# A change to a kernel

A Trainium2 kernel in Tile for eight cores. Each change is traced through the code before it is run; then its result is given, and at the end why.

## The inputs

From the reference program:

~~~python
D_MODEL = 1024
BATCH = 1
SEQ = 512
DEPTH = 2
GRID_W = 64
CTX_LEN = 256
N_DIFF_HEADS = 6
DIFF_HEAD_DIM = 64
DIFF_V_DIM = 2 * DIFF_HEAD_DIM
N_FOURIER_GROUPS = 4
FOURIER_GROUP_DIM = 64
ATTN_QK_W = N_DIFF_HEADS * 2 * DIFF_HEAD_DIM
ATTN_V_W = N_DIFF_HEADS * DIFF_V_DIM
FOURIER_W = N_FOURIER_GROUPS * FOURIER_GROUP_DIM
EVEN_IN_W = 2 * ATTN_QK_W + ATTN_V_W + FOURIER_W
EVEN_MIX_W = ATTN_V_W + FOURIER_W
CONV_K = 3
N_EXPERTS = 16
EC_CAPACITY_FACTOR = 2
D_EXPERT = 1024
ROPE_BASE = 10000.0
Q_BLOCK = 128
EPS = 1e-6
N_EVEN = (DEPTH + 1) // 2
N_ODD = DEPTH // 2
kernel_name = 'hybrid_diffattn_fourier_shortconv_ecmoe_dit'
_drawn_inputs = setup_float32
def setup_float32(seed: int = 0) -> dict:
    key = jax.random.key(0)
    ks = jax.random.split(key, 24)
    def nrm(k, shape, s):
        return jax.random.normal(k, shape, jnp.float32) * s
    D = D_MODEL
    return {
        'x': nrm(ks[0], (BATCH, SEQ, D), 1.0),
        'c': nrm(ks[1], (BATCH, D), 1.0),
        'ctx': nrm(ks[2], (BATCH, CTX_LEN, D), 1.0),
        'c_ctx': nrm(ks[3], (D,), 1.0),
        'ada_w': nrm(ks[4], (DEPTH, D, 6 * D), 0.5 * D ** -0.5),
        'ada_b': nrm(ks[5], (DEPTH, 6 * D), 0.02),
        'norm_mix': 1.0 + nrm(ks[6], (DEPTH, D), 0.02),
        'norm_ffn': 1.0 + nrm(ks[7], (DEPTH, D), 0.02),
        'attn_w_in': nrm(ks[8], (N_EVEN, D, EVEN_IN_W), D ** -0.5),
        'attn_q_norm': 1.0 + nrm(ks[9], (N_EVEN, DIFF_HEAD_DIM), 0.02),
        'attn_k_norm': 1.0 + nrm(ks[10], (N_EVEN, DIFF_HEAD_DIM), 0.02),
        'lam_q1': nrm(ks[11], (N_EVEN, DIFF_HEAD_DIM), 0.1),
        'lam_k1': nrm(ks[12], (N_EVEN, DIFF_HEAD_DIM), 0.1),
        'lam_q2': nrm(ks[13], (N_EVEN, DIFF_HEAD_DIM), 0.1),
        'lam_k2': nrm(ks[14], (N_EVEN, DIFF_HEAD_DIM), 0.1),
        'attn_subln': 1.0 + nrm(ks[15], (N_EVEN, DIFF_V_DIM), 0.02),
        'attn_w_out': nrm(ks[16], (N_EVEN, EVEN_MIX_W, D), EVEN_MIX_W ** -0.5),
        'conv_w_in': nrm(ks[17], (N_ODD, D, 3 * D), D ** -0.5),
        'conv_w': nrm(ks[18], (N_ODD, CONV_K, D), CONV_K ** -0.5),
        'conv_w_out': nrm(ks[19], (N_ODD, D, D), D ** -0.5),
        'router_w': nrm(ks[20], (DEPTH, D, N_EXPERTS), D ** -0.5),
        'moe_w_gate': nrm(ks[21], (DEPTH, N_EXPERTS, D, D_EXPERT), D ** -0.5),
        'moe_w_up': nrm(ks[22], (DEPTH, N_EXPERTS, D, D_EXPERT), D ** -0.5),
        'moe_w_down': nrm(ks[23], (DEPTH, N_EXPERTS, D_EXPERT, D), D_EXPERT ** -0.5),
    }
def setup_float32(seed=0):
    import zlib
    import numpy as np
    out = dict(_drawn_inputs(seed))
    spreads = {}
    factors = {'norm_mix': 4.19,
     'norm_ffn': 6.275,
     'attn_q_norm': 8.0,
     'attn_k_norm': 8.0,
     'lam_k1': 6.627,
     'lam_q2': 7.221,
     'lam_k2': 8.0,
     'attn_subln': 8.0}
    for name, (base, spread) in spreads.items():
        noise = np.random.default_rng([zlib.crc32(name.encode()), seed]).standard_normal(out[name].shape)
        drawn = base * np.exp(spread * noise) if base else spread * noise
        out[name] = __import__('jax').numpy.asarray(drawn.astype(out[name].dtype))
    for name, factor in factors.items():
        out[name] = (out[name] * factor).astype(out[name].dtype)
    return out
def setup_inputs():
    return {k: jnp.asarray(v).astype(jnp.bfloat16) for k, v in setup_float32(0).items()}
~~~

## The kernel

This version passes the check below. Parts that the changes do not touch are left out, as marked.

~~~python
import numpy as np
from concourse import mybir
import concourse.bass as bass
F = mybir.dt
ACT = mybir.ActivationFunctionType
ALU = mybir.AluOpType
AX = mybir.AxisListType
GROUPS = [list(range(8))]
EPS = 1e-6
def input_shard_spec():
    a = ("core_a", "core_b", "hbm")
    return {
        "moe_w_gate": (None, a, None, None),
        "moe_w_up": (None, a, None, None),
        "moe_w_down": (None, a, None, None),
        "ada_w": (None, None, a),
        "ada_b": (None, a),
        "conv_w": (None, None, a),
    }
def _tables():
    p = np.arange(128)
    ident = np.eye(128, dtype=np.float32)
    block = (p[:, None] // 64 == p[None, :] // 64).astype(np.float32)
    inv = 10000.0 ** (-np.arange(16, dtype=np.float32) / 16)
    d = p % 64
    f = inv[d % 16]
    isrow = (d < 32).astype(np.float32)
    sign = np.where((p % 32) < 16, -1.0, 1.0).astype(np.float32)
    r8 = np.arange(8, dtype=np.float32)
    c64 = np.arange(64, dtype=np.float32)
    cr = np.cos(f[:, None] * r8) * isrow[:, None]
    cc = np.cos(f[:, None] * c64) * (1 - isrow)[:, None]
    sr = np.sin(f[:, None] * r8) * (isrow * sign)[:, None]
    sc = np.sin(f[:, None] * c64) * ((1 - isrow) * sign)[:, None]
    sel2 = np.stack([(p < 64), (p >= 64)], 1).astype(np.float32)
    iota = np.broadcast_to(np.arange(64, dtype=np.float32), (128, 64))
    masks = np.stack([p == 3, p == 1], 1).astype(np.float32)
    c32 = np.concatenate([ident, block, cr, cc, sr, sc, sel2, iota, masks], 1).astype(np.float32)
    t = np.arange(512)
    ang = 2 * np.pi * ((t[:, None] * t[None, :]) % 512) / 512
    dft = np.concatenate([np.cos(ang), np.sin(ang)], 1).astype(np.float16)
    dft = dft.reshape(4, 128, 1024).transpose(1, 0, 2)
    k = np.arange(64)
    a64 = 2 * np.pi * ((k[:, None] * k[None, :]) % 64) / 64
    t64 = np.zeros((8, 64, 64), np.float16)
    for r in range(8):
        j = (r % 2) * 32 + np.arange(32)
        t64[r, :, :32] = np.cos(a64[:, j])
        t64[r, :, 32:] = -np.sin(a64[:, j])
    return c32, np.ascontiguousarray(dft), t64
def kernel(tc, ins, outs):
    import contextlib
    nc = tc.nc
    c32_np, dft_np, t64_np = _tables()
    c32_d = nc.inline_tensor(c32_np, name="cst32")
    dft_d = nc.inline_tensor(dft_np, name="cstdft")
    t64_d = nc.inline_tensor(t64_np, name="cstt64")
    NC32 = c32_np.shape[1]
    V, S, P, T, Q = nc.vector, nc.scalar, nc.gpsimd, nc.tensor, nc.sync
    pid = nc.partition_id()
    es = contextlib.ExitStack()
    with es:
        cp = es.enter_context(tc.sbuf_pool(name="cp", bufs=1))
        wp = es.enter_context(tc.sbuf_pool(name="wp", bufs=1))
        ps = es.enter_context(tc.psum_pool(name="ps", bufs=1))
        def big(shape, dt, name):
            return ps.tile(shape, dt, name=name, tag="big", bufs=3)
        last = {}
        def chained(q, inst):
            prev = last.get(q)
            if prev is not None:
                tc.add_manual_dep(inst.ins, prev, mybir.DependencyInfo(mybir.DependencyClass.NoSync, mybir.DependencyReason.DATA))
            last[q] = inst.ins.name
            return inst
        def ld(out, in_):
            return chained("q", Q.dma_start(out=out, in_=in_))
        def sml(shape, dt, name):
            return ps.tile(shape, dt, name=name, tag="sml", bufs=2)
        def exchange(jobs, shared):
            with tc.collective(replica_groups=GROUPS, shared_outs=[s[:] for s in shared], sems=len(jobs)) as cc:
                for sem, (o, i, kw, acq) in zip(cc.sems, jobs):
                    inc = cc.remote_dma_broadcast_einops(o, i, remote_sem=sem, **kw)
                    cc.wait_inc(sem, inc, acquire=[acq])
        def col(ap, shape):
            return ap.unsqueeze(2).to_broadcast(shape)
        c32 = cp.tile([128, NC32], F.float32, name="c32")
        rows = cp.tile([32, 128], F.bfloat16, name="rows")
        rows2 = cp.tile([32, 128], F.bfloat16, name="rows2")
        ident_b = cp.tile([128, 128], F.bfloat16, name="ident_b")
        ident_h = cp.tile([128, 128], F.float16, name="ident_h")
        adaw = cp.tile([128, 8, 768], F.bfloat16, name="adaw", tag="adaw")
        adab = cp.tile([1, 2, 768], F.bfloat16, name="adab")
        asrc = ins["ada_w"][0].rearrange("(k p) f -> p k f", p=128)
        ld(rows[0:8], ins["c"][0].rearrange("(k p) -> k p", p=128))
        chained("act0", S.dma_start(out=rows[8:16], in_=ins["c_ctx"][:].rearrange("(k p) -> k p", p=128)))
        for n in range(4):
            ld(adaw[:, 2 * n:2 * n + 2], asrc[:, 2 * n:2 * n + 2])
        chained("act0", S.dma_start(out=rows[16:32], in_=ins["norm_mix"][:].rearrange("l (k p) -> (l k) p", p=128)))
        chained("act0", S.dma_start(out=adab[:], in_=ins["ada_b"][:].unsqueeze(0)))
        S.preload_act_table_set("natural_log_exp_and_others")
        at = tc.sbuf_pool(name="attn", bufs=1)
        A = at.__enter__()
        xs = A.tile([128, 6, 1024], F.bfloat16, name="xs", tag="T1")
        xsrc = ins["x"][0].rearrange("(i p) d -> p i d", p=128)
        ld(xs[:, 0:2], xsrc[:, 0:2])
        ld(xs[:, 2:4], xsrc[:, 2:4])
        win = A.tile([128, 8, 384], F.bfloat16, name="win", tag="T3")
        wf = A.tile([128, 8, 64], F.bfloat16, name="wf")
        t64 = A.tile([64, 64], F.float16, name="t64")
        xo = A.tile([64, 1024], F.bfloat16, name="xo")
        lamv = cp.tile([1, 4, 64], F.bfloat16, name="lamv")
        ident, block = c32[:, 0:128], c32[:, 128:256]
        o0 = 256
        cr, cc_, sr, sc_ = (c32[:, o0:o0 + 8], c32[:, o0 + 8:o0 + 72], c32[:, o0 + 72:o0 + 80], c32[:, o0 + 80:o0 + 144])
        sel2 = c32[:, o0 + 144:o0 + 146]
        iota = c32[:, o0 + 146:o0 + 210]
        mskn, msks = c32[0:4, o0 + 210:o0 + 211], c32[0:4, o0 + 211:o0 + 212]
        V.memset(rows2[:], 0.0)
        epsc = cp.tile([128, 1], F.float32, name="epsc")
        V.memset(epsc[:], EPS)
        idf = A.tile([128, 128], F.float32, name="idf", tag="nhi")
        P.iota(idf[:], pattern=[[1, 128]], base=0, channel_multiplier=-1, allow_small_or_imprecise_dtypes=True)
        V.tensor_scalar(ident_b[:], idf[:], 0.0, None, op0=ALU.is_equal)
        V.tensor_scalar(ident_h[:], idf[:], 0.0, None, op0=ALU.is_equal)
        mean_b = cp.tile([128, 128], F.bfloat16, name="mean_b")
        V.memset(mean_b[:], 1.0 / 1024)
        ones_h = cp.tile([128, 128], F.float16, name="ones_h")
        V.memset(ones_h[:], 1.0)
        onesr = cp.tile([1, 128], F.float32, name="onesr")
        V.memset(onesr[:], 1.0)
        ones4 = cp.tile([128, 4], F.float32, name="ones4")
        V.memset(ones4[:], 1.0)
        epsw = cp.tile([4, 128], F.bfloat16, name="epsw")
        V.memset(epsw[:], 0.25 * 64 * EPS)
        prm_ps = sml([128, 64], F.bfloat16, "prm_ps")
        T.transpose(prm_ps[:, 0:32], rows[:], ident_b[0:32, 0:32])
        prm = cp.tile([128, 64], F.float32, name="prm")
# ... lines 138 to 141 left out
        sl = cp.tile([128, 16], F.float32, name="sl")
# ... lines 143 to 146 left out
        cv = cp.tile([128, 4, 8], F.bfloat16, name="cv")
# ... lines 148 to 150 left out
        bsel = cp.tile([1, 4], F.bfloat16, name="bsel")
# ... lines 152 to 154 left out
        def ada(l, wt, nv):
            ad = sml([128, 6, 2 * nv], F.float32, "ad")
            for k in range(8):
                for j in range(6):
                    T.matmul(ad[:, j], lhsT=wt[:, k, j * 128:(j + 1) * 128], rhs=cv[:, 0:2 * nv, k], start=(k == 0 and j == 0), stop=False, skip_group_check=True)
            for j in range(6):
                T.matmul(ad[:, j], lhsT=adab[0:1, l, j * 128:(j + 1) * 128], rhs=bsel[:, 0:2 * nv], start=False, stop=True, skip_group_check=True)
            adl = cp.tile([128, 6, nv], F.float32, name=f"adl{l}")
            V.tensor_reduce(adl[:], ad[:].rearrange("p j (v h) -> p j v h", h=2), op=ALU.add, axis=AX.X)
            al = cp.tile([128, 8, 6, nv], F.float32, name=f"adall{l}")
            exchange([(al[:], adl[:], dict(repeat="R p j v -> S p R j v"), al[:])], [al])
            return al[:].rearrange("p R j v -> p (R j) v"), adl
# ... lines 167 to 169 left out
        def ld_win(n):
            ld(win[:, :, n * 128:(n + 1) * 128], wsrc[:, :, bass.ds(pid * 128 + n * 768, 128)])
# ... lines 172 to 186 left out
        dft = cp.tile([128, 4, 1024], F.float16, name="dft", tag="adaw")
        ld(dft[:], dft_d[:])
        wts = {}
        WN = ("moe_w_gate", "moe_w_up", "moe_w_down")
        def load_moe(l, j, nm, qs, pool, gate_src=None):
            if qs[0] == 0:
                wts[l, nm, j] = pool.tile([128, 8, 1024], F.bfloat16, name=f"w{nm}{l}{j}", tag=f"{nm}{j}", bufs=1)
            w = wts[l, nm, j]
            src = ins[nm][l, j].rearrange("(k p) f -> p k f", p=128)
            if gate_src is not None:
                V.tensor_copy(w[0:1, 2 * qs[0], 0:1], gate_src)
            for q in qs:
                ld(w[:, 2 * q:2 * q + 2], src[:, 2 * q:2 * q + 2])
        load_moe(0, 0, WN[0], range(4), wp)
        load_moe(0, 0, WN[1], range(4), wp)
        wo = cp.tile([128, 8, 1024], F.bfloat16, name="wo", tag="wo")
        ld(wo[:, 0:6], ins["attn_w_out"][0, 0:768].rearrange("(k p) f -> p k f", p=128))
        ld(wo[:, 6:8], ins["attn_w_out"][0, 768:1024].rearrange("(p u) f -> p u f", u=2))
        wrt = cp.tile([128, 2, 8, 16], F.bfloat16, name="wrt")
# ... lines 206 to 209 left out
        def chunk(a, c, v=0):
            return a[:, c * 8:(c + 1) * 8, v]
        ssq = A.tile([128, 6], F.float32, name="ssq")
        rsx = A.tile([128, 6], F.float32, name="rsx")
        nrx = A.tile([128, 6], F.float32, name="nrx")
        junk = A.tile([128, 1024], F.bfloat16, name="junk", tag="junk")
        xT = A.tile([128, 8, 768], F.bfloat16, name="xT", tag="T2")
        nrow4 = A.tile([4, 768], F.bfloat16, name="nrow4")
        n2row = A.tile([4, 768], F.bfloat16, name="n2row")
        nhi = A.tile([4, 768], F.bfloat16, name="nhi", tag="nhi")
        nps = big([128, 1024], F.float32, "nps")
        def token_stats(a, b):
            S.activation(ssq[:, a:b], ssq[:, a:b], ACT.Ln, scale=1.0 / 1024, bias=epsc[:])
            S.activation(nrx[:, a:b], ssq[:, a:b], ACT.Exp, scale=0.5)
            S.activation(rsx[:, a:b], ssq[:, a:b], ACT.Exp, scale=-0.5)
            for i in range(a, b):
                dg = A.tile([128, 128], F.float32, name="dg", tag="dg", bufs=2)
                V.tensor_scalar_mul(dg[:], ident_b[:], nrx[:, i:i + 1])
                T.matmul(nps[0:4, i * 128:(i + 1) * 128], lhsT=ones4[:], rhs=dg[:], start=True, stop=True)
            n = slice(a * 128, b * 128)
            V.tensor_copy(nhi[:, n], nps[0:4, n])
            V.scalar_tensor_tensor(nrow4[:, n], nhi[:, n], mskn, nps[0:4, n], op0=ALU.mult, op1=ALU.subtract)
            S.activation(n2row[:, n], nps[0:4, n], ACT.Square)
        for i in range(6):
            S.activation(junk[:], xs[:, i], ACT.Square, accum_out=ssq[:, i:i + 1])
            tp = sml([128, 8, 128], F.bfloat16, "tp")
            for k in range(8):
                T.transpose(tp[:, k], xs[:, i, k * 128:(k + 1) * 128], ident_b[:])
            V.tensor_copy(xT[:, :, i * 128:(i + 1) * 128], tp[:])
            if i == 3:
                token_stats(0, 4)
        token_stats(4, 6)
        def affine(src, l, c_sh, v, nm, which, mul=1.0):
            a = cp.tile([128, 8], F.float32, name=nm)
            V.tensor_scalar(a[:], chunk(src, c_sh + 1, v), 1.0, mul, op0=ALU.add, op1=ALU.mult)
            V.tensor_mul(a[:], a[:], which[:, l * 8:(l + 1) * 8])
            return a
        ax = affine(ad0, 0, 0, 0, "ax", nmix)
        ac = affine(ad0, 0, 0, 1, "ac", nmix)
        sh4 = A.tile([128, 2, 8, 4], F.bfloat16, name="sh4")
        for v in range(2):
            V.tensor_copy(sh4[:, v], col(chunk(ad0, 0, v), [128, 8, 4]))
            V.tensor_sub(sh4[:, v, :, 2], chunk(ad0, 0, v), sh4[:, v, :, 0])
        whi = A.tile([128, 8, 384], F.bfloat16, name="whi", tag="T4")
        wlo = A.tile([128, 8, 384], F.bfloat16, name="wlo", tag="T5")
        wvx = A.tile([128, 8, 192], F.float16, name="wvx")
        wvc = A.tile([128, 8, 128], F.float16, name="wvc")
        for k in range(8):
            S.mul(whi[:, k, 0:128], win[:, k, 128:256], ax[:, k:k + 1])
            V.scalar_tensor_tensor(wlo[:, k, 0:128], win[:, k, 128:256], ax[:, k:k + 1], whi[:, k, 0:128], op0=ALU.mult, op1=ALU.subtract)
        for k in range(8):
            S.mul(whi[:, k, 128:256], win[:, k, 0:128], ax[:, k:k + 1])
            V.scalar_tensor_tensor(wlo[:, k, 128:256], win[:, k, 0:128], ax[:, k:k + 1], whi[:, k, 128:256], op0=ALU.mult, op1=ALU.subtract)
        for k in range(8):
            S.mul(whi[:, k, 256:384], win[:, k, 128:256], ac[:, k:k + 1])
            V.scalar_tensor_tensor(wlo[:, k, 256:384], win[:, k, 128:256], ac[:, k:k + 1], whi[:, k, 256:384], op0=ALU.mult, op1=ALU.subtract)
        wfT = A.tile([64, 8, 128], F.bfloat16, name="wfT", tag="junk")
        tp = sml([64, 8, 128], F.bfloat16, "tpf")
        for k in range(8):
            T.transpose(tp[:, k], wf[:, k], ident_b[:])
        S.copy(wfT[:], tp[:])
        gp = sml([128, 8, 64], F.float32, "gp")
        for k in range(8):
            T.matmul(gp[:, k], lhsT=wfT[:, k], rhs=t64[:], start=True, stop=True)
        G = A.tile([128, 8, 64], F.float16, name="G")
        S.copy(G[:], gp[:])
        for k in range(8):
            P.tensor_scalar(wvx[:, k, 0:128], win[:, k, 256:384], ax[:, k:k + 1], None, op0=ALU.mult)
            P.tensor_scalar(wvx[:, k, 128:192], G[:, k], ax[:, k:k + 1], None, op0=ALU.mult)
        for k in range(8):
            P.tensor_scalar(wvc[:, k], win[:, k, 256:384], ac[:, k:k + 1], None, op0=ALU.mult)
        cosT = A.tile([128, 8, 64], F.float32, name="cosT")
        sinT = A.tile([128, 8, 64], F.float32, name="sinT")
# ... lines 283 to 285 left out
        t1_ = A.tile([128, 2, 1280], F.float32, name="qksq", tag="T1")
        qk, sq = t1_[:, 0], t1_[:, 1]
        srow4 = A.tile([4, 832], F.bfloat16, name="srow4")
        shi = A.tile([4, 832], F.bfloat16, name="shi", tag="nhi")
        kp = big([128, 1024], F.float32, "kp")
        qp = big([128, 512], F.float32, "qp")
        swp = big([128, 1024], F.float32, "swp")
        def proj(dst, n0, n, wc):
            for hl, w in ((0, whi), (1, wlo)):
                for k in range(8):
                    T.matmul(dst, lhsT=w[:, k, wc:wc + 128], rhs=xT[:, k, n0:n0 + n], start=(hl == 0 and k == 0), stop=False)
        def shift(dst, n0, n, s0):
            T.matmul(dst, lhsT=srow4[:, s0:s0 + 128], rhs=nrow4[:, n0:n0 + n], start=False, stop=True)
        def evac(a, n, src, g):
            S.mul(qk[:, a:a + n], src, g)
            S.activation(sq[:, a:a + n], src, ACT.Square)
        def srows(v, o, w0, w1):
            for k in range(8):
                T.matmul(swp[0:4, o:o + w1 - w0], lhsT=sh4[:, v, k], rhs=win[:, k, w0:w1], start=(k == 0), stop=(k == 7))
        def srows_out(a, b):
            S.copy(shi[:, a:b], swp[0:4, a:b])
            V.scalar_tensor_tensor(srow4[:, a:b], shi[:, a:b], msks, swp[0:4, a:b], op0=ALU.mult, op1=ALU.subtract)
        prm_p2 = sml([128, 32], F.bfloat16, "prm_p2")
        T.transpose(prm_p2[:], rows2[:], ident_b[0:32, 0:32])
        V.tensor_copy(prm[:, 32:54], prm_p2[:, 0:22])
        proj(kp[:, 0:512], 0, 512, 0)
        srows(0, 0, 0, 256)
        srows(1, 512, 128, 256)
        srows_out(0, 256)
        srows_out(512, 640)
        shift(kp[:, 0:512], 0, 512, 128)
        evac(0, 512, kp[:, 0:512], gk)
        proj(qp[:], 0, 512, 128)
        shift(qp[:], 0, 512, 0)
        evac(768, 512, qp[:], gq)
        ssk = big([128, 1024], F.float32, "ssk")
        def sums(a, n):
            T.matmul(ssk[:, a:a + n], lhsT=block, rhs=sq[:, a:a + n], start=True, stop=False)
            T.matmul(ssk[:, a:a + n], lhsT=epsw[:], rhs=n2row[:, a:a + n], start=False, stop=True)
        proj(kp[:, 512:768], 512, 256, 256)
        shift(kp[:, 512:768], 512, 256, 512)
        sums(0, 512)
        evac(512, 256, kp[:, 512:768], gk)
        srv = sml([4, 2, 192], F.float32, "srv")
        for k in range(8):
            T.matmul(srv[:, 0, 0:128], lhsT=sh4[:, 0, k], rhs=win[:, k, 256:384], start=(k == 0), stop=(k == 7))
        for k in range(8):
            T.matmul(srv[:, 0, 128:192], lhsT=sh4[:, 0, k], rhs=G[:, k], start=(k == 0), stop=(k == 7))
        for k in range(8):
            T.matmul(srv[:, 1, 0:128], lhsT=sh4[:, 1, k], rhs=win[:, k, 256:384], start=(k == 0), stop=(k == 7))
        for v, n, o in ((0, 192, 256), (1, 128, 640)):
            S.copy(shi[:, o:o + n], srv[:, v, 0:n])
            V.scalar_tensor_tensor(srow4[:, o:o + n], shi[:, o:o + n], msks, srv[:, v, 0:n], op0=ALU.mult, op1=ALU.subtract)
        sums(512, 256)
        rkf = A.tile([128, 2, 768], F.float32, name="rkf", tag="T3")
        rk, kf = rkf[:, 0], rkf[:, 1]
        for a, b in ((0, 512), (512, 768)):
            S.activation(rk[:, a:b], ssk[:, a:b], ACT.Ln, scale=1.0 / 64)
            S.activation(rk[:, a:b], rk[:, a:b], ACT.Exp, scale=-0.5)
        ssq_ps = ssk[:, 768:776].rearrange("p (a b) -> p a b", a=4)
        for i in range(4):
            T.matmul(ssq_ps[:, i], lhsT=sq[:, 768 + i * 128:768 + (i + 1) * 128], rhs=sel2, start=True, stop=False)
            T.matmul(ssq_ps[:, i], lhsT=n2row[:, i * 128:(i + 1) * 128], rhs=epsw[:, 0:2], start=False, stop=True)
        rq = A.tile([128, 4, 2], F.float32, name="rq")
        nrq = A.tile([128, 4, 2], F.float32, name="nrq")
        S.activation(rq[:], ssq_ps, ACT.Ln)
        S.activation(rq[:], rq[:], ACT.Exp, scale=-0.5)
        V.tensor_scalar(nrq[:], rq[:], -1.0, None, op0=ALU.mult)
        shuf = [(i + 16) % 32 for i in range(32)]
        rt = A.tile([128, 3, 512], F.float32, name="rt", tag="T4")
        khl = A.tile([128, 2, 768], F.float16, name="khl", tag="T5")
        qhl = A.tile([128, 2, 512], F.bfloat16, name="qhl")
        def rope(a, dst, tmp):
            V.stream_shuffle(tmp, qk[:, a:a + 512], shuf)
            P.tensor_mul(dst, qk[:, a:a + 512], cosT)
            V.tensor_mul(tmp, tmp, sinT)
            V.tensor_add(dst, dst, tmp)
        rope(0, kf[:, 0:512], rt[:, 0])
        V.tensor_mul(kf[:, 0:512], kf[:, 0:512], rk[:, 0:512])
        S.copy(khl[:, 0, 0:512], kf[:, 0:512])
        V.tensor_sub(khl[:, 1, 0:512], kf[:, 0:512], khl[:, 0, 0:512])
        qf = rt[:, 2]
        rope(768, qf, rt[:, 1])
        S.copy(qhl[:, 0], qf)
        V.tensor_sub(qhl[:, 1], qf, qhl[:, 0])
        V.tensor_mul(kf[:, 512:768], qk[:, 512:768], rk[:, 512:768])
        S.copy(khl[:, 0, 512:768], kf[:, 512:768])
        V.tensor_sub(khl[:, 1, 512:768], kf[:, 512:768], khl[:, 0, 512:768])
        v16 = A.tile([128, 6, 128], F.float16, name="v16")
        z16 = A.tile([128, 4, 64], F.float16, name="z16")
        for i in range(6):
            vp = sml([128, 192], F.float32, "vp")
            n = 192 if i < 4 else 128
            w = wvx if i < 4 else wvc
            s0 = 256 if i < 4 else 640
            for k in range(8):
                T.matmul(vp[:, 0:n], lhsT=xT[:, k, i * 128:(i + 1) * 128], rhs=w[:, k, 0:n], start=(k == 0), stop=False)
            T.matmul(vp[:, 0:n], lhsT=nrow4[:, i * 128:(i + 1) * 128], rhs=srow4[:, s0:s0 + n], start=False, stop=True)
            S.mul(v16[:, i], vp[:, 0:128], rsx[:, i:i + 1])
            if i < 4:
                S.mul(z16[:, i], vp[:, 128:192], rsx[:, i:i + 1])
        lm = cp.tile([1, 2, 64], F.float32, name="lm")
        V.tensor_mul(lm[:], lamv[:, 0:2], lamv[:, 2:4])
        ls = cp.tile([1, 2], F.float32, name="ls")
        V.tensor_reduce(ls[:], lm[:], op=ALU.add, axis=AX.X)
        S.activation(ls[:], ls[:], ACT.Exp)
        V.tensor_sub(ls[:, 0:1], ls[:, 1:2], ls[:, 0:1])
        V.tensor_scalar_add(ls[:, 0:1], ls[:, 0:1], -0.2)
        lps = sml([128, 1], F.float32, "lps")
        T.matmul(lps[:], lhsT=onesr[:], rhs=ls[:, 0:1], start=True, stop=True)
        neglam = cp.tile([128, 1], F.float32, name="neglam")
        V.tensor_copy(neglam[:], lps[:])
        subl8 = cp.tile([128, 1], F.float32, name="subl8")
        V.tensor_scalar(subl8[:], subl, 0.8, None, op0=ALU.mult)
        oT = cp.tile([128, 512], F.float16, name="oT")
        yF = cp.tile([32, 512], F.float16, name="yF")
        t2_ = A.tile([128, 8, 768], F.float16, name="t2_", tag="T2")
        eall = t2_[:, 0:4]
        sps, sms, dgs, apss, oos, orrs = {}, {}, {}, {}, {}, {}
        a2v = [eall[:, j] for j in range(4)]
        def aTv(i):
            return t2_[:, 4 + i % 2].rearrange("p (k q) -> p k q", k=6)
        def pe_scores(*tiles):
            for im in tiles:
                sps[im] = big([128, 1024], F.float32, "sp")
            for o, n in ((0, 512), (512, 256)):
                for x, (qi, ki) in enumerate(((0, 0), (1, 0), (0, 1))):
                    for i, m in tiles:
                        r = slice(m * 64, (m + 1) * 64)
                        chained("pe", T.matmul(sps[i, m][:, o:o + n], lhsT=qhl[r, qi, i * 128:(i + 1) * 128], rhs=khl[r, ki, o:o + n], start=(x == 0), stop=(x == 2)))
        def dve_max(i, m):
            if m == 0:
                sms[i, "nb"] = A.tile([128, 2], F.float32, name="nb", tag="nb", bufs=2)
                sms[i, "sm"] = A.tile([128, 2], F.float32, name="sm", tag="sm", bufs=2)
            nb = sms[i, "nb"]
            chained("dve", V.reduce_max(nb[:, m:m + 1], sps[i, m][:, 0:768], axis=AX.X))
            chained("dve", V.tensor_scalar(nb[:, m:m + 1], nb[:, m:m + 1], nrq[:, i, m:m + 1], None, op0=ALU.mult))
        def act_exp(i, m):
            chained("act", S.activation(a2v[(2 * i + m) % 4], sps[i, m][:, 0:768], ACT.Exp, scale=rq[:, i, m:m + 1],
                                        bias=sms[i, "nb"][:, m:m + 1], accum_out=sms[i, "sm"][:, m:m + 1]))
        def dve_dg(i):
            sm = sms[i, "sm"]
            chained("dve", V.reciprocal(sm[:], sm[:]))
            for m in range(2):
                d0 = (2 * i + m) % 4 * 128
                dgs[i, m] = t2_[:, 6, d0:d0 + 128]
                if m == 0:
                    chained("dve", V.tensor_scalar(dgs[i, m], ident_h[:], sm[:, 0:1], None, op0=ALU.mult))
                else:
                    chained("dve", V.tensor_scalar(dgs[i, m], ident_h[:], sm[:, 1:2], neglam[:], op0=ALU.mult, op1=ALU.mult))
        def pe_probs(i):
            for h in range(2):
                aps = apss[i, h] = sml([128, 3, 128], F.float32, "aps")
                for kt in range(3):
                    for m in range(2):
                        kt_ = h * 3 + kt
                        kk = kt_ * 128
                        chained("pe", T.matmul(aps[:, kt], lhsT=a2v[(2 * i + m) % 4][:, kk:kk + 128], rhs=dgs[i, m], start=(m == 0), stop=(m == 1)))
        def act_cp(i):
            chained("act", S.copy(aTv(i)[:, 0:3], apss[i, 0][:]))
        def dve_cp(i):
            chained("dve", V.tensor_copy(aTv(i)[:, 3:6], apss[i, 1][:]))
        def pe_pv(i):
            oos[i] = sml([128, 2, 128], F.float32, "oo")
            for kt in range(6):
                chained("pe", T.matmul(oos[i][:, 0], lhsT=v16[:, kt], rhs=aTv(i)[:, kt], start=(kt == 0), stop=(kt == 5)))
        def act_sq(i):
            osq = orrs[i, "q"] = A.tile([128, 128], F.float16, name="osq", tag="osq", bufs=2)
            chained("act", S.activation(osq[:], oos[i][:, 0], ACT.Square, scale=0.125))
        def pe_ss(i):
            chained("pe", T.matmul(oos[i][:, 1], lhsT=ones_h[:], rhs=orrs[i, "q"][:], start=True, stop=True))
        def act_rs(i):
            orr = orrs[i] = A.tile([128, 128], F.float32, name="orr", tag="orr", bufs=2)
            chained("act", S.activation(orr[:], oos[i][:, 1], ACT.Ln, scale=64.0 / 128, bias=epsc[:]))
            chained("act", S.activation(orr[:], orr[:], ACT.Exp, scale=-0.5))
        def dve_o(i):
            chained("dve", V.scalar_tensor_tensor(oT[:, i * 128:(i + 1) * 128], oos[i][:, 0], subl8[:], orrs[i][:], op0=ALU.mult, op1=ALU.mult))
        def fourier():
            fps = big([32, 512], F.float32, "fps")
            for i in range(4):
                for h in range(2):
                    chained("pe", T.matmul(fps[:], lhsT=z16[:, i, h * 32:(h + 1) * 32], rhs=dft[:, i, h * 512:(h + 1) * 512], start=(i == 0 and h == 0), stop=(i == 3 and h == 1)))
            chained("act", S.mul(yF[:], fps[:], float(1.0 / np.sqrt(512.0 * 64.0))))
        pe_scores((0, 0), (0, 1))
        pe_scores((1, 0))
        dve_max(0, 0)
        act_exp(0, 0)
        dve_max(0, 1)
        act_exp(0, 1)
        pe_scores((1, 1))
        dve_max(1, 0)
        for i in range(4):
            dve_dg(i)
            pe_probs(i)
            if i < 3:
                act_exp(i + 1, 0)
                dve_max(i + 1, 1)
            act_cp(i)
            dve_cp(i)
            if i < 3:
                act_exp(i + 1, 1)
            if i < 2:
                pe_scores((i + 2, 0))
            pe_pv(i)
            act_sq(i)
            pe_ss(i)
            if i < 2:
                pe_scores((i + 2, 1))
                dve_max(i + 2, 0)
            act_rs(i)
            dve_o(i)
            if i == 2:
                fourier()
        tb = cp.tile([128, 4, 512], F.bfloat16, name="tb")
        for i in range(4):
            tbi = A.tile([128, 512], F.float32, name="tbi", tag="junk")
            P.iota(tbi[:].rearrange("p (a q) -> p a q", a=4), pattern=[[1, 4], [4, 128]], base=-i, channel_multiplier=-4,
                   allow_small_or_imprecise_dtypes=True)
            P.tensor_scalar(tb[:, i], tbi[:], 0.0, -1e-37, op0=ALU.is_lt, op1=ALU.mult)
        xoT = cp.tile([128, 8, 64], F.float32, name="xoT")
        tp = sml([128, 8, 64], F.bfloat16, "tpo")
        for k in range(8):
            T.transpose(tp[:, k], xo[:, k * 128:(k + 1) * 128], ident_b[0:64, 0:64])
        S.copy(xoT[:], tp[:])
        wr32 = cp.tile([128, 2, 8, 16], F.float32, name="wr32")
        V.tensor_copy(wr32[:], wrt[:])
        def router_prep(l, ad, nm):
            af = affine(ad, l, 3, 0, "af" + nm, nffn)
            aw = cp.tile([128, 8, 16], F.float32, name="aw" + nm)
            V.tensor_mul(aw[:], wr32[:, l], col(af[:], [128, 8, 16]))
            sp = sml([64, 16], F.float32, "shr")
            for m in range(8):
                T.matmul(sp[:], lhsT=chunk(ad, 3)[:, m:m + 1].to_broadcast([128, 64]), rhs=wr32[:, l, m], start=(m == 0), stop=(m == 7))
            sb = cp.tile([64, 16], F.float32, name="shrb" + nm)
            V.tensor_copy(sb[:], sp[:])
            return af, aw, sb
        rp0 = router_prep(0, ad0, "a")
        at.__exit__(None, None, None)
        B = es.enter_context(tc.sbuf_pool(name="late", bufs=1))
        oTr = cp.tile([128, 8, 64], F.float16, name="oTr")
        yFr = cp.tile([128, 2, 64], F.float16, name="yFr")
# ... lines 527 to 532 left out
        adaw1 = cp.tile([128, 8, 768], F.bfloat16, name="adaw1", tag="adaw")
        asrc1 = ins["ada_w"][1].rearrange("(k p) f -> p k f", p=128)
        for n in range(2):
            ld(adaw1[:, 4 * n:4 * n + 4], asrc1[:, 4 * n:4 * n + 4])
        def out_proj(w, rhs_k, gcol, xin, nm, order):
            yp = sml(B3, F.float32, "yp" + nm)
            x1 = cp.tile(B3, F.float32, name="x1" + nm)
            for m in range(8):
                for n, k in enumerate(order):
                    T.matmul(yp[:, m], lhsT=w[:, k, m * 128:(m + 1) * 128], rhs=rhs_k(k), start=(n == 0), stop=(n == 7))
                V.scalar_tensor_tensor(x1[:, m], yp[:, m], gcol[:, m:m + 1], xin[:, m], op0=ALU.mult, op1=ALU.add)
            return x1
        def moe(l, x1, rp, sh, gcol, nm, hooks):
            af, aw, shrb = rp
            sqs = B.tile(B3, F.bfloat16, name="nsq", tag="nsq", bufs=1)
            lgm = sml([64, 32], F.float32, "lgm")
            lg, ms = lgm[:, 0:16], lgm[:, 16:17]
            htp = big([64, 1024], F.float32, "htp")
            for m in range(8):
                S.activation(sqs[:, m], x1[:, m], ACT.Square)
                T.matmul(lg, lhsT=x1[:, m], rhs=aw[:, m], start=(m == 0), stop=(m == 7), skip_group_check=True)
                T.transpose(htp[:, m * 128:(m + 1) * 128], x1[:, m], ident)
                T.matmul(ms, lhsT=sqs[:, m], rhs=mean_b[:, 0:1], start=False, stop=(m == 7), skip_group_check=True)
            r64 = B.tile([64, 1], F.float32, name="r64", tag="r64", bufs=1)
            S.activation(r64[:], ms, ACT.Ln, bias=epsc[0:64])
            S.activation(r64[:], r64[:], ACT.Exp, scale=-0.5)
            lgs = B.tile([64, 16], F.float32, name="lgs", tag="lgs", bufs=1)
            V.scalar_tensor_tensor(lgs[:], lg, r64[:], shrb[:], op0=ALU.mult, op1=ALU.add)
            mx = B.tile([64, 1], F.float32, name="mx", tag="mx", bufs=1)
            V.tensor_reduce(mx[:], lgs[:], op=ALU.max, axis=AX.X, negate=True)
            aff = B.tile([64, 16], F.float32, name="aff", tag="aff", bufs=1)
            asum = B.tile([64, 1], F.float32, name="asum", tag="asum", bufs=1)
            S.activation(aff[:], lgs[:], ACT.Exp, bias=mx[:], accum_out=asum[:])
            hm = B.tile([64, 1024], F.float16, name="hm", tag="hm", bufs=1)
            V.reciprocal(asum[:], asum[:])
            V.tensor_scalar(aff[:], aff[:], asum[:], None, op0=ALU.mult)
            V.tensor_scalar_mul(hm[:, 0:512], htp[:, 0:512], r64[:])
            S.mul(hm[:, 512:1024], htp[:, 512:1024], r64[:])
            acol = B.tile([128, 4, 2], F.float32, name="acol", tag="acol", bufs=1)
            hall = B.tile([128, 4, 1024], F.float16, name="hall", tag="X1", bufs=1)
# ... lines 573 to 575 left out
            ], [acol, hall])
            ar = big([128, 2, 4, 128], F.float32, "ar")
            for j in range(2):
                for i in range(4):
                    T.transpose(ar[:, j, i], acol[:, i, j:j + 1].to_broadcast([128, 128]), ident)
            rank = B.tile([128, 4, 2], F.float32, name="rank", tag="rank", bufs=1)
            cj = B.tile([128, 512], F.bfloat16, name="cj", tag="cj", bufs=1)
            sel = B.tile([128, 4, 2, 64], F.float16, name="sel", tag="sel", bufs=1)
            selg = B.tile([128, 4, 2, 64], F.float16, name="selg", tag="selg", bufs=1)
            xg = big([128, 8, 128], F.float32, "xg")
            for i in range(4):
                for j in range(2):
                    V.scalar_tensor_tensor(cj[:], ar[:, j].rearrange("p a q -> p (a q)"), acol[:, i, j:j + 1], tb[:, i],
                                           op0=ALU.subtract, op1=ALU.is_gt, accum_out=rank[:, i, j:j + 1])
                V.tensor_tensor(sel[:, i], iota.unsqueeze(1).to_broadcast([128, 2, 64]), col(rank[:, i], [128, 2, 64]), op=ALU.is_equal)
                for m in range(8):
                    T.matmul(xg[:, m], lhsT=hall[:, i, m * 128:(m + 1) * 128], rhs=sel[:, i].rearrange("p j s -> p (j s)"),
                             start=(i == 0 and m % 4 == 0), stop=(i == 3), skip_group_check=True)
            P.tensor_mul(selg[:].rearrange("p i j s -> p (i j) s"), sel[:].rearrange("p i j s -> p (i j) s"),
                         col(acol[:].rearrange("p i j -> p (i j)"), [128, 8, 64]))
            xg16 = B.tile([128, 8, 128], F.float16, name="xg16", tag="xg16", bufs=1)
# ... lines 597 to 602 left out
            act = B.tile([128, 2, 8, 64], F.float16, name="act", tag="act", bufs=1)
            for j in range(2):
# ... lines 605 to 617 left out
                th = B.tile([128, 8, 64], F.float32, name="th", tag="th", bufs=1)
# ... lines 619 to 625 left out
                if j == 0:
# ... lines 627 to 629 left out
                    sgT = B.tile([128, 128, 4], F.float16, name="sgT", tag="sgT", bufs=1)
                    S.copy(sgT[:].rearrange("p q i -> p i q"), stp[:])
                    hooks["ffn0"]()
            y16 = B.tile([128, 1024], F.float16, name="y16", tag="y16", bufs=1)
            part, rec, mp = [], [], []
            x2 = cp.tile(B3, F.float32 if l == 0 else F.bfloat16, name="x2" + nm)
# ... lines 636 to 643 left out
            for n in range(2):
                pt = B.tile([128, 8, 4, 64], F.float16, name="part", tag=f"part{n}", bufs=1)
# ... lines 646 to 651 left out
                rec.append(B.tile([128, 8, 4, 64], F.float16, name="rec", tag=f"rec{n}", bufs=1))
# ... lines 653 to 664 left out
        def after_gather0(xg16):
            wc = B.tile([128, 8, 384], F.bfloat16, name="wc")
            late["wc"] = wc
            V.tensor_copy(wc[0:1, 0, 0:1], xg16[0:1, 7, 0:1])
            csrc = ins["conv_w_in"][0].rearrange("(k p) f -> p k f", p=128)
            for n in range(3):
                ld(wc[:, :, n * 128:(n + 1) * 128], csrc[:, :, bass.ds(pid * 128 + n * 1024, 128)])
            wo1 = cp.tile([128, 8, 1024], F.bfloat16, name="wo1", tag="wo")
            late["wo1"] = wo1
            for n in range(4):
                ld(wo1[:, 2 * n:2 * n + 2], ins["conv_w_out"][0].rearrange("(k p) f -> p k f", p=128)[:, 2 * n:2 * n + 2])
        def after_ffn0():
# ... lines 677 to 681 left out
            wcs = cp.tile([128, 8, 384], F.float16, name="wcs", tag="adaw")
            for k in range(8):
                P.tensor_scalar(wcs[:, k], wc[:, k], am1[:, k:k + 1], None, op0=ALU.mult)
            sh2 = cp.tile([128, 8, 2], F.bfloat16, name="sh2")
# ... lines 686 to 691 left out
            cb = cp.tile([128, 3], F.float32, name="cb")
            V.tensor_reduce(cb[:], bp[:], op=ALU.add, axis=AX.X)
            gm64 = cp.tile([128, 8], F.float32, name="gm64")
            V.tensor_scalar_mul(gm64[:], chunk(ad1, 2), 64.0)
            cw64 = cp.tile([128, 3], F.float32, name="cw64")
# ... lines 697 to 699 left out
        def after_recv0(rc):
            load_moe(1, 0, WN[0], range(3, 4), wp, rc[0:1, 0, 0, 0:1])
        x2 = moe(0, x1, rp0, chunk(ad0, 3), chunk(ad0, 5), "a", dict(gather=after_gather0, ffn0=after_ffn0, recv=after_recv0))
        ad1 = late["ad1"]
        sqs = B.tile(B3, F.bfloat16, name="nsq", tag="nsq", bufs=1)
# ... lines 705 to 708 left out
        r1 = B.tile([128, 64], F.float32, name="r1")
        S.activation(r1[:], nss[:], ACT.Ln, bias=epsc[:])
        S.activation(r1[:], r1[:], ACT.Exp, scale=-0.5)
        h1 = B.tile(B3, F.float16, name="h1")
        h1T = []
        for n in range(2):
            q = slice(4 * n, 4 * n + 4)
            V.tensor_tensor(h1[:, q], x2[:, q], r1[:].unsqueeze(1).to_broadcast([128, 4, 64]), op=ALU.mult)
            h1T.append(B.tile([128, 8, 4, 64], F.float16, name="h1T", tag=f"part{n}", bufs=1))
# ... lines 718 to 724 left out
        z = B.tile([128, 514], F.float32, name="z")
# ... lines 726 to 730 left out
        u1 = B.tile([128, 512], F.float32, name="u1")
# ... lines 732 to 734 left out
        u16 = B.tile([128, 512], F.float16, name="u16")
        V.scalar_tensor_tensor(u16[:], cps[2], cb[:, 0:1], u1[:], op0=ALU.add, op1=ALU.mult)
        ur = B.tile([128, 8, 64], F.float16, name="ur")
# ... lines 738 to 741 left out
        def after_gather1(xg16):
            load_moe(1, 1, WN[1], range(1, 4), wp, xg16[0:1, 7, 0:1])
            load_moe(1, 0, WN[2], range(4), wp)
            load_moe(1, 1, WN[2], range(4), B)
# ... lines 746 to 748 left out
        om = B.tile([64, 1024], F.bfloat16, name="om")
        oalls = []
        odst = outs[0][0].rearrange("(p i) f -> p i f", i=4)
        for n in range(2):
# ... lines 753 to 756 left out
            oalls.append(B.tile([128, 4, 512], F.bfloat16, name="oall", tag=f"part{n}", bufs=1))
# ... lines 758 to 761 left out
~~~

## The check

Each version is built for the chip and then run in the instruction-level simulator with its race detector on. The run must end, and the outputs must be finite and agree with the reference within bounds. A version can fail by a data race, a semaphore race, a deadlock, NaN or inf, wrong values, a read of memory that it has not written, or a refusal by the build. The simulator fills memory that was never written with NaN and refuses most reads of bytes that still belong to an earlier tile. Tile gives a tile its slot at its first write; tiles of one tag take their slots in the order in which the code first writes them, while other ready work may be reordered; a deadlock over slots is found when the kernel is built.

## Change 1, to the kernel above

~~~diff
--- before.py
+++ after.py
@@ -47,13 +47,18 @@
         j = (r % 2) * 32 + np.arange(32)
         t64[r, :, :32] = np.cos(a64[:, j])
         t64[r, :, 32:] = -np.sin(a64[:, j])
-    return c32, np.ascontiguousarray(dft), t64
+    tok = 4 * p[:, None] + np.arange(4)[None, :]
+    oth = (4 * np.arange(128)[None, :] + np.arange(4)[:, None]).reshape(-1)
+    import ml_dtypes
+    tb = np.where(oth[None, None, :] < tok[:, :, None], -1e-37, 0.0).astype(ml_dtypes.bfloat16)
+    return c32, np.ascontiguousarray(dft), t64, tb
 def kernel(tc, ins, outs):
     import contextlib
     nc = tc.nc
-    c32_np, dft_np, t64_np = _tables()
+    c32_np, dft_np, t64_np, tb_np = _tables()
     c32_d = nc.inline_tensor(c32_np, name="cst32")
     dft_d = nc.inline_tensor(dft_np, name="cstdft")
+    tb_d = nc.inline_tensor(tb_np, name="csttb")
     t64_d = nc.inline_tensor(t64_np, name="cstt64")
     NC32 = c32_np.shape[1]
     V, S, P, T, Q = nc.vector, nc.scalar, nc.gpsimd, nc.tensor, nc.sync
@@ -309,10 +314,10 @@
         T.transpose(prm_p2[:], rows2[:], ident_b[0:32, 0:32])
         V.tensor_copy(prm[:, 32:54], prm_p2[:, 0:22])
         proj(kp[:, 0:512], 0, 512, 0)
-        srows(0, 0, 0, 256)
-        srows(1, 512, 128, 256)
-        srows_out(0, 256)
-        srows_out(512, 640)
+        srows(0, 0, 0, 384)
+        srows(1, 512, 128, 384)
+        srows_out(0, 384)
+        srows_out(512, 768)
         shift(kp[:, 0:512], 0, 512, 128)
         evac(0, 512, kp[:, 0:512], gk)
         proj(qp[:], 0, 512, 128)
@@ -326,16 +331,11 @@
         shift(kp[:, 512:768], 512, 256, 512)
         sums(0, 512)
         evac(512, 256, kp[:, 512:768], gk)
-        srv = sml([4, 2, 192], F.float32, "srv")
-        for k in range(8):
-            T.matmul(srv[:, 0, 0:128], lhsT=sh4[:, 0, k], rhs=win[:, k, 256:384], start=(k == 0), stop=(k == 7))
-        for k in range(8):
-            T.matmul(srv[:, 0, 128:192], lhsT=sh4[:, 0, k], rhs=G[:, k], start=(k == 0), stop=(k == 7))
-        for k in range(8):
-            T.matmul(srv[:, 1, 0:128], lhsT=sh4[:, 1, k], rhs=win[:, k, 256:384], start=(k == 0), stop=(k == 7))
-        for v, n, o in ((0, 192, 256), (1, 128, 640)):
-            S.copy(shi[:, o:o + n], srv[:, v, 0:n])
-            V.scalar_tensor_tensor(srow4[:, o:o + n], shi[:, o:o + n], msks, srv[:, v, 0:n], op0=ALU.mult, op1=ALU.subtract)
+        srv = sml([4, 64], F.float32, "srv")
+        for k in range(8):
+            T.matmul(srv[:], lhsT=sh4[:, 0, k], rhs=G[:, k], start=(k == 0), stop=(k == 7))
+        S.copy(shi[:, 384:448], srv[:])
+        V.scalar_tensor_tensor(srow4[:, 384:448], shi[:, 384:448], msks, srv[:], op0=ALU.mult, op1=ALU.subtract)
         sums(512, 256)
         rkf = A.tile([128, 2, 768], F.float32, name="rkf", tag="T3")
         rk, kf = rkf[:, 0], rkf[:, 1]
@@ -373,17 +373,17 @@
         V.tensor_sub(khl[:, 1, 512:768], kf[:, 512:768], khl[:, 0, 512:768])
         v16 = A.tile([128, 6, 128], F.float16, name="v16")
         z16 = A.tile([128, 4, 64], F.float16, name="z16")
-        for i in range(6):
+        def v_proj(i):
             vp = sml([128, 192], F.float32, "vp")
             n = 192 if i < 4 else 128
             w = wvx if i < 4 else wvc
             s0 = 256 if i < 4 else 640
             for k in range(8):
-                T.matmul(vp[:, 0:n], lhsT=xT[:, k, i * 128:(i + 1) * 128], rhs=w[:, k, 0:n], start=(k == 0), stop=False)
-            T.matmul(vp[:, 0:n], lhsT=nrow4[:, i * 128:(i + 1) * 128], rhs=srow4[:, s0:s0 + n], start=False, stop=True)
-            S.mul(v16[:, i], vp[:, 0:128], rsx[:, i:i + 1])
+                chained("pe", T.matmul(vp[:, 0:n], lhsT=xT[:, k, i * 128:(i + 1) * 128], rhs=w[:, k, 0:n], start=(k == 0), stop=False))
+            chained("pe", T.matmul(vp[:, 0:n], lhsT=nrow4[:, i * 128:(i + 1) * 128], rhs=srow4[:, s0:s0 + n], start=False, stop=True))
+            chained("act", S.mul(v16[:, i], vp[:, 0:128], rsx[:, i:i + 1]))
             if i < 4:
-                S.mul(z16[:, i], vp[:, 128:192], rsx[:, i:i + 1])
+                chained("act", S.mul(z16[:, i], vp[:, 128:192], rsx[:, i:i + 1]))
         lm = cp.tile([1, 2, 64], F.float32, name="lm")
         V.tensor_mul(lm[:], lamv[:, 0:2], lamv[:, 2:4])
         ls = cp.tile([1, 2], F.float32, name="ls")
@@ -399,7 +399,7 @@
         V.tensor_scalar(subl8[:], subl, 0.8, None, op0=ALU.mult)
         oT = cp.tile([128, 512], F.float16, name="oT")
         yF = cp.tile([32, 512], F.float16, name="yF")
-        t2_ = A.tile([128, 8, 768], F.float16, name="t2_", tag="T2")
+        t2_ = A.tile([128, 8, 768], F.float16, name="t2_", tag="T1")
         eall = t2_[:, 0:4]
         sps, sms, dgs, apss, oos, orrs = {}, {}, {}, {}, {}, {}
         a2v = [eall[:, j] for j in range(4)]
@@ -446,7 +446,8 @@
         def dve_cp(i):
             chained("dve", V.tensor_copy(aTv(i)[:, 3:6], apss[i, 1][:]))
         def pe_pv(i):
-            oos[i] = sml([128, 2, 128], F.float32, "oo")
+            home = sps[i + 2, 1] if i < 2 else big([128, 1024], F.float32, "oo")
+            oos[i] = home[:, 768:1024].rearrange("p (a q) -> p a q", a=2)
             for kt in range(6):
                 chained("pe", T.matmul(oos[i][:, 0], lhsT=v16[:, kt], rhs=aTv(i)[:, kt], start=(kt == 0), stop=(kt == 5)))
         def act_sq(i):
@@ -471,37 +472,40 @@
         dve_max(0, 0)
         act_exp(0, 0)
         dve_max(0, 1)
+        for i in range(6):
+            v_proj(i)
         act_exp(0, 1)
         pe_scores((1, 1))
         dve_max(1, 0)
         for i in range(4):
+            if i < 3:
+                act_exp(i + 1, 0)
             dve_dg(i)
+            if i < 2:
+                pe_scores((i + 2, 0))
+            if i > 0:
+                pe_ss(i - 1)
+                act_rs(i - 1)
             pe_probs(i)
             if i < 3:
-                act_exp(i + 1, 0)
                 dve_max(i + 1, 1)
-            act_cp(i)
-            dve_cp(i)
-            if i < 3:
                 act_exp(i + 1, 1)
-            if i < 2:
-                pe_scores((i + 2, 0))
-            pe_pv(i)
-            act_sq(i)
-            pe_ss(i)
             if i < 2:
                 pe_scores((i + 2, 1))
                 dve_max(i + 2, 0)
-            act_rs(i)
-            dve_o(i)
-            if i == 2:
+            act_cp(i)
+            dve_cp(i)
+            if i > 0:
+                dve_o(i - 1)
+            if i == 3:
                 fourier()
+            pe_pv(i)
+            act_sq(i)
+        pe_ss(3)
+        act_rs(3)
+        dve_o(3)
         tb = cp.tile([128, 4, 512], F.bfloat16, name="tb")
-        for i in range(4):
-            tbi = A.tile([128, 512], F.float32, name="tbi", tag="junk")
-            P.iota(tbi[:].rearrange("p (a q) -> p a q", a=4), pattern=[[1, 4], [4, 128]], base=-i, channel_multiplier=-4,
-                   allow_small_or_imprecise_dtypes=True)
-            P.tensor_scalar(tb[:, i], tbi[:], 0.0, -1e-37, op0=ALU.is_lt, op1=ALU.mult)
+        ld(tb[:], tb_d[:])
         xoT = cp.tile([128, 8, 64], F.float32, name="xoT")
         tp = sml([128, 8, 64], F.bfloat16, "tpo")
         for k in range(8):
~~~

### Trace

1. The diff, in order.
 - `_tables` also returns `tb`, a bf16 [128,4,512] host table, and `kernel` makes it the inline tensor `csttb`.
 - `srows`/`srows_out` widen to 0:384 and 512:768 in `swp`, `shi` and `srow4`.
 - `srv` shrinks to [4,64], for the G columns only.
 - The V projection loop becomes `v_proj(i)`, chained on "pe" and "act", called later.
 - `t2_` moves from tag T2 to T1.
 - `oos[i]` moves from an `sml` tile to columns 768:1024 of a `big` tile.
 - The attention loop is reordered, with `pe_ss`, `act_rs` and `dve_o` one trip late.
 - `tb` is loaded by DMA in place of iota and compare.

2. Is the host table the old table? The old value at partition p, row i, column a*128+q is a + 4q - 4p - i, tested below 0. The new `oth` has shape (4,128), entry [a,q] = 4q+a, flattened a-major, so column a*128+q holds 4q+a; `tok[p,i]` = 4p+i. For p=1, i=2, a=3, q=0: the old value is 3-4-2 = -3, and the new test is 3 < 6. Both give -1e-37, a normal bf16 number. `p` is still `np.arange(128)` at that point. Source and destination are both bf16 [128,4,512], so the DMA from the sync queue casts nothing, and `tb` in `cp` keeps its size. The DMA has no earlier writer of `tb` to meet, and Tile makes the reading `scalar_tensor_tensor` wait for it.

3. Are all columns of `srow4` that are read still written? `srows(0,0,0,384)` fills `swp[0:4,0:384]`, within the first 2 KiB bank; `srows(1,512,128,384)` fills 512:768, within the second. `srows_out` then writes `srow4` 0:384 and 512:768; the small `srv` writes 384:448. Readers: q shift at 0:128, k shift at 128:256, context k at 512:640, `v_proj` at 256:448 for i<4 and 640:768 for i=4,5. The second group starts at window column 128, so offset 640 corresponds to window column 256, the V columns. Every read is covered; 448:512 and 768:832 are never read. G was already a bare `rhs` there, written by `S.copy(G[:], gp[:])`.

4. Can `t2_` take T1? `xs` is 6*1024*2 = 12288 bytes, `t1_` is 2*1280*4 = 10240, `t2_` is 8*768*2 = 12288, so the slot does not grow. The first write of `t2_` is `act_exp(0, 0)`. The readers of `t1_` are `sums`, the `ssq_ps` matmuls, both `rope` calls and `V.tensor_mul(kf[:, 512:768], qk[:, 512:768], ...)`; all stand earlier in the code and none depends on an exp. Would T2 have been impossible? `v_proj` now reads `xT` after that first exp, so keeping T2 would have made a cycle; T1 avoids it, and `xT` keeps its own slot.

5. `sml` has two slots. Code order is now `srv`, `lps`, vp0..vp5, then aps. `lps` needs `ls`, which comes from `lamv`, and is released by the `neglam` copy; neither waits for a vp. Each vp is released by its `S.mul` to `v16` and, for i<4, to `z16`. The act chain is exp(0,0), those muls, exp(0,1); the pe chain is scores (0,0),(0,1),(1,0), v_proj 0..5, scores (1,1). vp2 waits on the muls of vp0, which wait on exp(0,0), which waits on earlier scores, `dve_max(0,0)`, `rq` and the readers of `t1_` listed in step 4, none of which waits for a vp. No cycle forms.

6. Slots of `big`, three of them: sp00 s0, sp01 s1, sp10 s2.
 - sp11 needs s0, freed by exp(0,0), earlier on the act chain.
 - Trip 0: exp(1,0) runs first, sp20 takes s1 after exp(0,1), and sp21 takes s2 after exp(1,0) and `dve_max(1,0)`.
 - Trip 1: sp30 takes s0 after exp(1,1), issued in trip 0; sp31 takes s1 after exp(2,0), issued at the top of trip 1. sp21 is held until `dve_o(0)`, which nobody needs earlier.
 - Trip 2: the new `oo` takes s0 after exp(3,0), or s2 after `dve_o(0)`.
 - Trip 3: fps and `oo` need two slots; sp21 and sp31 ended with `dve_o(0)` and `dve_o(1)`.
 Each release precedes its request in code order, so the chains cannot close a loop.

7. Does the shared score bank lose data? `pe_pv(0)` writes `sps[2,1][:,768:1024]`, in the bank that also holds scores 512:768. `pe_scores((2,1))` precedes it on the pe chain and its last matmul has x==2, so no partial sum is open. The Trainium skill's PSUM page says `first_mm` clears bits over the whole bank and leaves unwritten bytes readable. `dve_max(2,1)` and exp(2,1) read 0:768 later and find the data intact. `pe_ss(0)` again uses start=True at 896:1024, after pv's kt==5; pv's result remains for `dve_o(0)`.

8. Could PE and ACT or DVE collide there? In trip 1 `pe_ss(0)` and `act_rs(0)` touch the bank before `dve_max(2,1)` and exp(2,1), and `dve_o(0)` follows. All are accesses to one tile, so Tile serializes two engines in the same bank. The resulting edges follow code order, agreeing with the three chains.

9. Reuse inside `t2_`. exp(2,0) at the top of trip 1 writes a2v[0], last read by `pe_probs(0)` in trip 0; exp(3,0) writes a2v[2], last read by `pe_probs(1)`. `dve_dg(2)` rewrites the diagonals of trip 0 after their matmuls. aTv alternates rows 4 and 5, row 6 holds diagonals: no overlap. `nb`, `sm`, `osq` and `orr` have two buffers; osq2 is requested after `pe_ss(0)`, orr2 after `dve_o(0)`. `sps[i+2, 1]` is in the dict before `pe_pv(i)` for i=0,1.

10. The tail: `pe_ss(3)`, `act_rs(3)`, `dve_o(3)` complete `oT` columns 384:512; `fourier` at i==3 writes `yF` once, with `z16` complete. Both are ready before the unseen exchange of `oT` and `yF`.

11. Weighing. No step found a fault. The riskiest access is pv's start=True in the live score bank; it closes on `pe_scores((i + 2, 1))` standing earlier on the pe chain, with the cleared region's data preserved. Acceptance of a bf16 inline tensor is the main remainder. A pass is forecast.

Verdict before the run: it passes the check (chance of passing: 87 in 100).

### Result

The version passed the check.

## Why change 1 passed

A near version deadlocked:

~~~text
concourse.bass_interp.DeadlockException: Deadlock detected!
Tile t2__659 (needed by I-685, InstActivation from kernel.py::424) is waiting for a slot of tag 'T2' of pool 'attn' (bufs=1); all of that tag's slots are held by xT_289.
Tile vp_712 (needed by I-713, InstMatmult from kernel.py::382) is waiting for a slot of tag 'sml' of pool 'ps' (bufs=2); all of that tag's slots are held by vp_688, vp_700.
If the tiles on a line above must be live at the same time, raise bufs= for their tag or give some of them another tag.
Core 0, ins I-698, InstActivation from kernel.py::384 deadlocked waiting for instruction I-685, InstActivation from kernel.py::424 to start in instruction I-698
[cut]
~~~

From that version to this one:

~~~diff
--- before.py
+++ after.py
@@ -400,5 +400,5 @@
         oT = cp.tile([128, 512], F.float16, name="oT")
         yF = cp.tile([32, 512], F.float16, name="yF")
-        t2_ = A.tile([128, 8, 768], F.float16, name="t2_", tag="T2")
+        t2_ = A.tile([128, 8, 768], F.float16, name="t2_", tag="T1")
         eall = t2_[:, 0:4]
         sps, sms, dgs, apss, oos, orrs = {}, {}, {}, {}, {}, {}
~~~

The easiest place to break was the slot of `t2_`. Its first write is `act_exp(0, 0)`, and the changed order puts `v_proj(i)` after that exp while `v_proj` still reads `xT`. With `t2_` on tag T2, the slot holds `xT` until all six projections finish.

The near version's message shows the ring. `t2__659` waits for T2, held by `xT_289`. `vp_712` waits for an `sml` slot, held by `vp_688` and `vp_700`. I-698, an activation, waits for I-685, the activation that needs `t2_`. That wait is the "act" chain: `chained("act", S.mul(v16[:, i], ...))` is ordered behind the exp, so the two vp tiles are not released, the later projections cannot run, and `xT` is not released. The message names no operand, but its line numbers, counted from the hunk headers of the diff, do: line 384 is that `S.mul` to `v16`, and line 424 is the activation in `act_exp`.

`tag="T1"` opens the ring. T1 was used by `xs`, then `qksq`, whose readers (`sums`, the `ssq_ps` matmuls, both `rope` calls, the `kf[:, 512:768]` multiply) all stand earlier and depend on no `act_exp`. T1 already has 6*1024*2 = 12288 bytes per partition, exactly what 8*768*2 needs. The rule, that a tile takes its slot at its first write once a slot of its tag is free, comes from the checker's statement and the message.

The trace in hindsight. Step 4 decided it: it found that T2 would make a cycle and listed the T1 readers that close before `act_exp(0, 0)`; step 5 supplied the "act" and "pe" chains. Two details are false as written, and neither changes the order. Step 4 says that none of the T1 readers depends on an exp; the `kf[:, 512:768]` multiply reads `rk`, which an `ACT.Exp` writes, and what holds is that none depends on an `act_exp`. Step 7 says that `pe_pv(0)` writes columns 768:1024; it writes 768:896, and `pe_ss(0)` writes the rest. The result settles the doubt of step 11 about the bf16 inline tensor, and of steps 7 and 8 about the shared bank in the simulator only; the chip was not run.

To carry over. When work is moved behind the first write of a tile that reuses a tag, check that none of the moved instructions still reads the tag's earlier holder, following `chained` order and the small PSUM slots as part of the wait cycle.
